# A change to a kernel

A Trainium2 kernel in Tile. Each change is traced through the code before it is run; then its result is given, and at the end why.

## The inputs

From the reference program:

~~~python
D_MODEL = 1024
BATCH = 1
SEQ = 256
DEPTH = 1
GRID_W = 64
CTX_LEN = 256
MLA_HEADS = 8
MLA_Q_RANK = 256
MLA_KV_RANK = 256
MLA_NOPE = 64
MLA_ROPE = 32
MLA_V = 64
MLA_SCALE = (MLA_NOPE + MLA_ROPE) ** -0.5
Q_BLOCK = 128
RET_HEADS = 4
RET_DK = 128
RET_DV = 128
RET_CHUNK = 128
D_FF = 2816
CONV_WIDTH = 3
ROPE_BASE = 10000.0
EPS = 1e-6
MLA_WIDTH = MLA_HEADS * MLA_V
RET_WIDTH = RET_HEADS * RET_DV
MIX_WIDTH = MLA_WIDTH + RET_WIDTH
IN_SIZES = (MLA_Q_RANK, MLA_KV_RANK, MLA_ROPE, RET_HEADS * RET_DK, RET_HEADS * RET_DK, RET_WIDTH, RET_WIDTH)
IN_SPLITS = tuple(int(v) for v in np.cumsum(IN_SIZES)[:-1])
IN_COLS = int(sum(IN_SIZES))
CHUNK = 64
D_MIX = D_MODEL
SWA_HEAD_DIM = 64
SWA_HEADS = (D_MIX // 2) // SWA_HEAD_DIM
SWA_KV_HEADS = 2
SWA_WIDTH = SWA_HEADS * SWA_HEAD_DIM
SWA_KV_WIDTH = SWA_KV_HEADS * SWA_HEAD_DIM
WINDOW = 128
WINDOW_CHUNKS = WINDOW // CHUNK
HGRN_HEAD_DIM = 128
HGRN_WIDTH = D_MIX - SWA_WIDTH
D_IN = sum(IN_SIZES_2)
MEM_LEN = 256
def setup_inputs(seed=0):
    out = dict(first_inputs(seed))
    for name, value in second_inputs(seed + 1).items():
        if name != "x":
            out[name + "_2"] = value
    return out
def setup_inputs(seed=0):
    import zlib
    import numpy as np
    out = dict(_drawn_inputs(seed))
    spreads = {}
    factors = {'g_norm1': 7.161,
     'g_q': 8.0,
     'g_kv': 8.0,
     'g_ret': 8.0,
     'g_norm2': 6.408,
     'conv_b': 6.005,
     'sinks_2': 64.0,
     'hgrn_lb_2': 5.966}
    for name, (base, spread) in spreads.items():
        noise = np.random.default_rng([zlib.crc32(name.encode()), seed]).standard_normal(out[name].shape)
        drawn = base * np.exp(spread * noise) if base else spread * noise
        out[name] = __import__('jax').numpy.asarray(drawn.astype(out[name].dtype))
    for name, factor in factors.items():
        out[name] = (out[name] * factor).astype(out[name].dtype)
    return out
~~~

## The kernel

This version passes the check below. Parts that the changes do not touch are left out, as marked.

~~~python
import math
from contextlib import ExitStack, nullcontext
import numpy as np
import concourse.bass as bass
import concourse.tile as tile
from concourse import mybir
F32 = mybir.dt.float32
F32R = mybir.dt.float32r
BF16 = mybir.dt.bfloat16
U32 = mybir.dt.uint32
AF = mybir.ActivationFunctionType
ALU = mybir.AluOpType
AX = mybir.AxisListType
PSUM = bass.MemoryType.PSUM
P = 128
T = 256
D = 1024
KD = D // P
FF = 2816
KF = FF // P
EPS = 1e-6
LAG = 6
GPS = [(g, k) for g in (2, 4, 3, 5) for k in range(8)]
PR = {}
FM_COLS = {}
_o = 0
for _n, _w in (("c", 8), ("c_ctx", 8), ("g_norm1", 8), ("g_norm2", 8), ("g_q", 2), ("g_kv", 2),
               ("conv0", 44), ("conv1", 44), ("conv2", 44), ("conv_b", 44), ("g_mem", 8),
               ("g_mix_pre", 8), ("g_x_pre", 8), ("g_ffn_pre", 8), ("lb0", 4), ("lb1", 4), ("b_sc1", 8)):
    FM_COLS[_n] = (_o, _o + _w)
    _o += _w
NFM = _o
ROW_COLS = {}
_o = 0
for _n, _w in (("g_ret", 512), ("onorm", 128), ("sinks", 8), ("ret_decay", 8), ("g_final", 1024),
               ("g_mix_post", 1024), ("g_x_post", 1024), ("g_ffn_post", 1024), ("b_ada", 6144)):
    ROW_COLS[_n] = (_o, _o + _w)
    _o += _w
NROW = _o
CST = {}
_o = 0
for _n, _w in (("ident", 128), ("mcos", 64), ("msin", 64), ("rcos", 128), ("rsin", 256), ("wexp", 4),
               ("rpos", 384), ("rneg", 384), ("ipos", 256)):
    CST[_n] = (_o, _o + _w)
# ... lines 45 to 53 left out
def body(tc, A, out):
    nc = tc.nc
    es = ExitStack()
    with es:
        _body(nc, tc, A, out, es)
def _body(nc, tc, A, out, es):
    pool = lambda name, bufs=1, **kw: es.enter_context(tc.tile_pool(name=name, bufs=bufs, **kw))
    hp = lambda n: tc.high_priority(offset=PR[n]) if PR.get(n) else nullcontext()
    def prio(n):
        def wrap(f):
            def g(*a, **k):
                with hp(n):
                    return f(*a, **k)
            return g
        return wrap
    cp = pool("cp")
    ps = pool("ps", space=PSUM)
    sm = pool("sm", bufs=3)
    per = pool("per")
    def acc_tile():
        return ps.tile([P, 512], F32, tag="acc", name="acc", bufs=4)
    def tr_tile():
        return ps.tile([P, 512], F32, tag="tr", name="tr", bufs=2)
    def at_tile():
        return ps.tile([P, 512], F32, tag="at", name="at", bufs=2)
    def small(w=1, tag="sm", bufs=None):
        kw = {} if bufs is None else {"bufs": bufs}
        return sm.tile([P, w], F32, tag=f"{tag}{w}", name=f"{tag}{w}", **kw)
    fm = cp.tile([P, NFM], F32, name="fm")
    nc.sync.dma_start(fm, A["fm"])
    FM = lambda n, i=None: (fm[:, FM_COLS[n][0]:FM_COLS[n][1]] if i is None
                            else fm[:, FM_COLS[n][0] + i:FM_COLS[n][0] + i + 1])
    def bc_row(dst, name, a=0, b=None):
        o, e = ROW_COLS[name]
        e = e if b is None else o + b
        o = o + a
        nc.sync.dma_start(dst, A["rows"][0:1, o:e].broadcast_to([P, e - o]))
    mhalf = cp.tile([P, 8], F32, name="mhalf")
    nc.vector.memset(mhalf, -0.5)
    ones = cp.tile([P, P], F32, name="ones")
    nc.vector.memset(ones, 1.0)
    ident = cp.tile([P, P], F32, name="ident")
    nc.sync.dma_start(ident, A["cst1"][:, 0:128])
    junk = cp.tile([P, 512], BF16, name="junk")
    def finish_rstd(ss, n, w=1, mul=None):
        r = small(w, "rs")
        nc.gpsimd.tensor_scalar(out=r, in0=ss, scalar1=1.0 / n, scalar2=EPS, op0=ALU.mult, op1=ALU.add)
        nc.gpsimd.tensor_tensor(out=r, in0=r, in1=mhalf[:, 0:w], op=ALU.pow)
        return r
    def rms(parts, n):
        parts = [p[:, i:min(i + 512, p.shape[-1])] for p in parts for i in range(0, p.shape[-1], 512)]
        ss = small(len(parts), "ss")
        for i, a in enumerate(parts):
            w = a.shape[-1]
            nc.scalar.activation(junk[:, 0:w], a, AF.Square, accum_out=ss[:, i:i + 1])
        if len(parts) > 1:
            s1 = small(1, "ss")
            nc.vector.tensor_tensor(out=s1, in0=ss[:, 0:1], in1=ss[:, 1:2], op=ALU.add)
            ss = s1
        return finish_rstd(ss, n)
    def split_from(h, l, src):
        nc.scalar.copy(h, src)
        nc.vector.tensor_tensor(out=l, in0=src, in1=h.bitcast(F32), op=ALU.subtract)
    def transpose_split(src, dh, dl, nblk):
        for b in range(0, nblk, 4):
            m = min(4, nblk - b)
            t = tr_tile()
            for j in range(m):
                nc.tensor.transpose(t[:, j * P:(j + 1) * P], src[:, (b + j) * P:(b + j + 1) * P], ident)
            tv = t[:, 0:m * P].rearrange("p (j n) -> p j n", j=m)
            split_from(dh[:, b:b + m, :], dl[:, b:b + m, :], tv)
    class Xt:
        def __init__(self, pl, tag, nk, n, bufs):
            self.h = pl.tile([P, nk, n], F32R, tag=tag + "h", name=tag + "h", bufs=bufs)
            self.l = pl.tile([P, nk, n], F32R, tag=tag + "l", name=tag + "l", bufs=bufs)
        def half(self, t):
            return self.h[:, :, t * P:(t + 1) * P], self.l[:, :, t * P:(t + 1) * P]
    def mm3(accs, xh, xl, wh, wl, first, last):
        for i, a in enumerate(accs):
            nc.tensor.matmul(a, lhsT=xh, rhs=wh[i], start=first, stop=False)
        for i, a in enumerate(accs):
            nc.tensor.matmul(a, lhsT=xh, rhs=wl[i], start=False, stop=False)
        for i, a in enumerate(accs):
            nc.tensor.matmul(a, lhsT=xl, rhs=wh[i], start=False, stop=last)
    class Weights:
        def __init__(self, pl, nraw, nsplit):
            self.base, self.nraw, self.nsplit = pl, nraw, nsplit
            self.ext, self.next, self.n = None, 0, 0
        def extend(self, pl, nsplit):
            self.ext, self.next, self.n = pl, nsplit, 0
        def raw(self):
            return self.base.tile([P, 1024], F32, tag="raw", name="raw", bufs=self.nraw)
        def pair(self):
            n = self.n
            self.n += 1
            late = self.ext is not None and (n // self.next) % 2
            pl, tag, bufs = (self.ext, "x", self.next) if late else (self.base, "w", self.nsplit)
            return [pl.tile([P, 1024], F32R, tag=tag + c, name=tag + c, bufs=bufs) for c in "hl"]
        def unit(self, ap, nk, width, gains=None):
            n = nk * width
            raw = self.raw()
# ... lines 155 to 172 left out
    class Unit:
        def __init__(self, W, ap, ks, width, gain=None):
            self.W, self.ap, self.ks, self.width, self.gain = W, ap, ks, width, gain
            self.t = None
        def get(self):
            if self.t is None:
                g = None if self.gain is None else [FM(self.gain, k) for k in self.ks]
                self.t = self.W().unit(self.ap, len(self.ks), self.width, g)
            return self.t
    def units_for(W, w, c0, width, K, gain=None):
        nk = max(1, min(K, 1024 // width))
        res = []
        for k in range(0, K, nk):
            res.append(Unit(W, w[k * P:(k + nk) * P, c0:c0 + width], list(range(k, k + nk)), width, gain))
        return res
    def gemm_unit(accs, xs, u, K):
        wh, wl = u.get()
        for j, k in enumerate(u.ks):
            o = j * u.width
            step = u.width if u.width <= 512 else 512
            whs = [wh[:, o + i:o + i + step] for i in range(0, u.width, step)]
            wls = [wl[:, o + i:o + i + step] for i in range(0, u.width, step)]
            mm3(accs, xs[0][:, k, :], xs[1][:, k, :], whs, wls, k == 0, k == K - 1)
    xr = [per.tile([P, D], F32, name=f"xr{t}") for t in range(2)]
    KV = lambda shape, dt=F32: per.tile(list(shape), dt, tag="kv", name="kv", bufs=4)
    kTm = [KV((P, 4, T)) for _ in range(2)]
    vm = [KV((P, D)) for _ in range(2)]
    A2 = per.tile([P, 8], F32, name="A2")
    B2 = per.tile([P, 8], F32, name="B2")
    XT = lambda: Xt(per, "xT", 8, T, 2)
    bct = lambda: per.tile([P, D], F32, tag="bc", name="bc", bufs=2)
    WP = Weights(pool("wp"), 5, 4)
    W = lambda: WP
    silc = cp.tile([P, 8, 2], F32, name="silc")
    nc.scalar.activation(silc.rearrange("p k s -> p s k"), fm[:, 0:16].rearrange("p (s k) -> p s k", s=2), AF.Silu)
    with ExitStack() as e1:
        p1 = lambda name, bufs=1: e1.enter_context(tc.tile_pool(name=name, bufs=bufs))
        s = p1("s1")
        S8 = lambda shape=(P, 8, T), dt=F32: s.tile(list(shape), dt, tag="s8", name="s8", bufs=4)
        S4 = lambda shape=(P, 1024), dt=F32: s.tile(list(shape), dt, tag="s4", name="s4", bufs=9)
        S2 = lambda shape=(P, 512), dt=F32: s.tile(list(shape), dt, tag="s2", name="s2", bufs=5)
        S1 = lambda shape=(P, 256), dt=F32: s.tile(list(shape), dt, tag="s1k", name="s1k", bufs=3)
        c1 = s.tile([P, NC1 - 128], F32, name="c1")
        C1 = lambda n: c1[:, CST[n][0] - 128:CST[n][1] - 128]
        memr = []
        for t in range(2):
            m = S4()
            nc.sync.dma_start(m, A["mem"][t * P:(t + 1) * P, :])
            memr.append(m)
        memT_h = S8(dt=F32R)
        memT_l = S8(dt=F32R)
        for t in range(2):
            r = rms([memr[t]], D)
            mn = S4()
            nc.scalar.activation(mn, memr[t], AF.Copy, scale=r)
            transpose_split(mn, memT_h[:, :, t * P:(t + 1) * P], memT_l[:, :, t * P:(t + 1) * P], 8)
        def ada_acc(g, eng=None):
            a = S4()
            nc.gpsimd.memset(a, 0.0)
            o = ROW_COLS["b_ada"][0] + g * 1024
            nc.sync.dma_start(a[0:1, :], A["rows"][0:1, o:o + 1024])
            return a
        def ada_unit(g, k, accs):
            raw = W().raw()
            nc.sync.dma_start(raw, A["w_ada"][k * P:(k + 1) * P, g * 1024:(g + 1) * 1024])
            if (g, k) in GPS:
                a, off = accs[0]
                nc.scalar.activation(raw, raw, AF.Copy, scale=silc[:, k, off:off + 1])
                nc.gpsimd.tensor_tensor(out=a, in0=a, in1=raw, op=ALU.add)
                return
            for a, off in accs:
                nc.vector.scalar_tensor_tensor(out=a, in0=raw, scalar=silc[:, k, off:off + 1], in1=a,
                                               op0=ALU.mult, op1=ALU.add)
        def ada_fm(acc, dst):
            for b in range(0, 8, 4):
                t = tr_tile()
                for j in range(4):
                    nc.tensor.matmul(t[:, j:j + 1], lhsT=acc[:, (b + j) * P:(b + j + 1) * P], rhs=ones[:, 0:1],
                                     start=True, stop=True)
                nc.vector.tensor_copy(dst[:, b:b + 4], t[:, 0:4])
        def ada_bc(acc, dst):
            for i in range(2):
                t = tr_tile()
                nc.tensor.matmul(t, lhsT=ones, rhs=acc[:, i * 512:(i + 1) * 512], start=True, stop=True)
                nc.scalar.copy(dst[:, i * 512:(i + 1) * 512], t)
        def scale_gain(dst, sc, gname):
            nc.vector.scalar_tensor_tensor(out=dst, in0=sc, scalar=1.0, in1=FM(gname), op0=ALU.add, op1=ALU.mult)
        acc0 = [ada_acc(0), ada_acc(0)]
        mem_steps = []
        for g in range(2):
            st = {}
            def k_step(u, i, g=g, st=st):
                if i == 0:
                    st["acc"] = [acc_tile(), acc_tile()]
                wh, wl = u.get()
                for j, k in enumerate(u.ks):
                    for wt, xt, fl in ((wh, memT_h, 0), (wh, memT_l, 1), (wl, memT_h, 2)):
                        for b in range(4):
                            nc.tensor.matmul(st["acc"][b // 2][:, (b % 2) * T:(b % 2 + 1) * T],
                                             lhsT=wt[:, j * 512 + b * P:j * 512 + (b + 1) * P],
                                             rhs=xt[:, k, :], start=k == 0 and fl == 0 and b % 2 == 0,
                                             stop=k == 7 and fl == 2, skip_group_check=True)
                if i == 3:
                    for b in range(2):
# ... lines 277 to 280 left out
        for g in range(2):
            st = {}
            def v_step(u, i, g=g, st=st):
                if i == 0:
                    st["acc"] = [acc_tile(), acc_tile()]
                for t in range(2):
                    sl = slice(t * P, (t + 1) * P)
                    gemm_unit([st["acc"][t]], (memT_h[:, :, sl], memT_l[:, :, sl]), u, 8)
                    if i == 3:
                        nc.scalar.copy(vm[t][:, g * 512:(g + 1) * 512], st["acc"][t])
            for i, u in enumerate(units_for(W, A["wv_x"], g * 512, 512, 8, "g_mem")):
                mem_steps.append(lambda u=u, i=i, f=v_step: f(u, i))
        xnT = S8()
        cnT = S8()
        @prio("nt")
        def norm_T(src, dst, t):
            r = rms([src], D)
            n = S4()
            nc.scalar.activation(n, src, AF.Copy, scale=r)
            for b in range(0, 8, 4):
                tt = tr_tile()
                for j in range(4):
                    nc.tensor.transpose(tt[:, j * P:(j + 1) * P], n[:, (b + j) * P:(b + j + 1) * P], ident)
                nc.scalar.copy(dst[:, b:b + 4, t * P:(t + 1) * P], tt.rearrange("p (j n) -> p j n", j=4))
        sc_ps = [at_tile() for _ in range(2)]
        def ada_pe(k):
            raw = W().raw()
            nc.sync.dma_start(raw, A["w_ada"][k * P:(k + 1) * P, 1024:2048])
            for i in range(2):
                nc.tensor.matmul(sc_ps[i][0:2, :], lhsT=silc[:, k, :], rhs=raw[:, i * 512:(i + 1) * 512],
                                 start=k == 0, stop=k == 7)
        n_mem = 0
        for i in range(16):
            if i == 3:
                for t in range(2):
                    nc.sync.dma_start(xr[t], A["x"][t * P:(t + 1) * P, :])
            if i == 6:
                ctxr = []
                for t in range(2):
                    m = S4()
                    nc.sync.dma_start(m, A["ctx"][t * P:(t + 1) * P, :])
                    ctxr.append(m)
            if i == 8:
                nc.sync.dma_start(c1, A["cst1"][:, 128:NC1])
            if i % 2 == 1:
                ada_unit(0, i // 2, [(acc0[0], 0), (acc0[1], 1)])
            else:
                ada_pe(i // 2)
            if i % 3 != 2 and n_mem < 10:
                mem_steps[n_mem]()
                n_mem += 1
            if i == 6:
                for t in range(2):
                    norm_T(xr[t], xnT, t)
            if i == 9:
                for t in range(2):
                    norm_T(ctxr[t], cnT, t)
        scr = S4((2, 1024))
        for i in range(2):
            nc.scalar.copy(scr[:, i * 512:(i + 1) * 512], sc_ps[i][0:2, :])
        sct = tr_tile()
        for k in range(8):
            nc.tensor.transpose(sct[:, 2 * k:2 * k + 2], scr[:, k * P:(k + 1) * P], ident[0:2, 0:2])
        sc1 = small(16, "sc1", 1)
        for i in range(2):
            nc.vector.tensor_tensor(out=sc1[:, i * 8:i * 8 + 8], in0=sct[:, 0:16].rearrange("p (k s) -> p k s", s=2)[:, :, i],
                                    in1=FM("b_sc1"), op=ALU.add)
        @prio("mod")
        def mod_split(xnT, acc_sh, sc, nm):
            sh = small(8, "mod" + nm, 1)
            ada_fm(acc_sh, sh)
            scale_gain(sc, sc, "g_norm1")
            X = XT()
            for k in range(8):
                if k % 2:
                    nc.scalar.activation(xnT[:, k, :], xnT[:, k, :], AF.Identity, scale=sc[:, k:k + 1],
                                         bias=sh[:, k:k + 1])
                else:
                    nc.vector.tensor_scalar(out=xnT[:, k, :], in0=xnT[:, k, :], scalar1=sc[:, k:k + 1],
                                            scalar2=sh[:, k:k + 1], op0=ALU.mult, op1=ALU.add)
                if k % 4 == 3:
                    q = slice(k - 3, k + 1)
                    split_from(X.h[:, q, :], X.l[:, q, :], xnT[:, q, :])
            return X
        hx = mod_split(xnT, acc0[0], sc1[:, 0:8], "x")
        for i in range(10, 16):
            mem_steps[i]()
        rdec = cp.tile([P, 8], F32, name="rdec")
        bc_row(rdec, "ret_decay")
        lg = cp.tile([P, 8], F32, name="lg")
        nc.scalar.activation(lg, rdec, AF.Exp)
        nc.vector.tensor_scalar(out=lg, in0=lg, scalar1=-1.0, scalar2=None, op0=ALU.mult)
        wst = cp.tile([P, 2, 2, 4], F32, name="wst")
# ... lines 374 to 377 left out
        nc.scalar.activation(wst, wst, AF.Exp)
        rqT = S4((P, 4, T))
        rkT = S4((P, 4, T))
        vx = S4((P, 2, 512))
        vc = S4((P, 2, 512))
        kcf = S4((P, 2, 512))
        kcb = S4((P, 2, 512))
        ada_queue = [(g, k) for g in (2, 4, 3, 5) for k in range(8)]
        ada_cur = {}
        gt1 = bct()
        gt2 = bct()
        def ada_tick(n=1):
            for _ in range(n):
                if not ada_queue:
                    return
                g, k = ada_queue.pop(0)
                if k == 0:
                    ada_cur[g] = ada_acc(g)
                ada_unit(g, k, [(ada_cur[g], 0)])
                if k == 7:
                    a = ada_cur[g]
                    if g == 2:
                        ada_bc(a, gt1)
                    elif g == 5:
                        ada_bc(a, gt2)
                    elif g == 3:
                        ada_fm(a, B2)
                    else:
                        ada_fm(a, A2)
                        scale_gain(A2, A2, "g_norm2")
        def proj(c0, width, toks, ticks=(1, 0), mid=None):
            us = units_for(W, A["w_in"], c0, width, 8)
            accs = [[acc_tile()] for _ in toks]
            for i, u in enumerate(us):
                for a, xs in zip(accs, toks):
                    gemm_unit([a[0][:, 0:width]], xs, u, 8)
                ada_tick(ticks[i % 2])
                if i == 1 and mid is not None:
                    mid()
            return [a[0] for a in accs]
        TX = [hx.half(0), hx.half(1)]
        hc = []
        @prio("rope")
        def ret_rope(acc, t, dstT):
            t1 = S2()
            t2 = S2()
            av = acc.rearrange("p (h s n) -> p h s n", h=4, s=2)
            t1v = t1.rearrange("p (h s n) -> p (h s) n", h=4, s=2)
            t2v = t2.rearrange("p (h s n) -> p h s n", h=4, s=2)
            cosb = C1("rcos")[:, t * 64:(t + 1) * 64].unsqueeze(1).broadcast_to([P, 8, 64])
            nc.vector.tensor_tensor(out=t1v, in0=acc.rearrange("p (h n) -> p h n", h=8), in1=cosb, op=ALU.mult)
            for sd in range(2):
                sn = C1("rsin")[:, t * 128 + sd * 64:t * 128 + (sd + 1) * 64].unsqueeze(1).broadcast_to([P, 4, 64])
                nc.vector.tensor_tensor(out=t2v[:, :, sd, :], in0=av[:, :, 1 - sd, :], in1=sn, op=ALU.mult)
            nc.vector.tensor_tensor(out=t1, in0=t1, in1=t2, op=ALU.add)
            tt = tr_tile()
            for h in range(4):
                nc.tensor.transpose(tt[:, h * P:(h + 1) * P], t1[:, h * P:(h + 1) * P], ident)
            nc.scalar.copy(dstT[:, :, t * P:(t + 1) * P], tt.rearrange("p (h n) -> p h n", h=4))
        accs = proj(544, 512, TX, mid=lambda: hc.append(mod_split(cnT, acc0[1], sc1[:, 8:16], "c")))
        TC = [hc[0].half(0), hc[0].half(1)]
        for t in range(2):
            ret_rope(accs[t], t, rqT)
        us = units_for(W, A["w_in"], 0, 544, 8)
        aq = [acc_tile() for _ in range(2)]
        akv = [acc_tile() for _ in range(2)]
        akc = [at_tile() for _ in range(2)]
        for u in us:
            wh, wl = u.get()
            k = u.ks[0]
            for t in range(2):
                xh, xl = TX[t][0][:, k, :], TX[t][1][:, k, :]
                mm3([aq[t][:, 0:256], akv[t][:, 0:288]], xh, xl, [wh[:, 0:256], wh[:, 256:544]],
                    [wl[:, 0:256], wl[:, 256:544]], k == 0, k == 7)
            for t in range(2):
                xh, xl = TC[t][0][:, k, :], TC[t][1][:, k, :]
                mm3([akc[t][:, 0:288]], xh, xl, [wh[:, 256:544]], [wl[:, 256:544]], k == 0, k == 7)
            ada_tick()
        cqT_h = S2((P, 2, T), F32R)
        cqT_l = S2((P, 2, T), F32R)
        ckT_h = S4((P, 2, 512), F32R)
        ckT_l = S4((P, 2, 512), F32R)
        rq_rs = []
        kpe = s.tile([P, 4, 32], F32, name="kpe")
        for t in range(2):
            cq = S1()
            nc.scalar.copy(cq, aq[t][:, 0:256])
            r = small(1, "rq", 2)
            ss = small(1, "ss")
            nc.scalar.activation(junk[:, 0:256], aq[t][:, 0:256], AF.Square, accum_out=ss)
            nc.gpsimd.tensor_scalar(out=r, in0=ss, scalar1=1.0 / 256, scalar2=EPS, op0=ALU.mult, op1=ALU.add)
            nc.gpsimd.tensor_tensor(out=r, in0=r, in1=mhalf[:, 0:1], op=ALU.pow)
            rq_rs.append(r)
            transpose_split(cq, cqT_h[:, :, t * P:(t + 1) * P], cqT_l[:, :, t * P:(t + 1) * P], 2)
        def rope32(dst, src, t, nh):
            cb = C1("mcos")[:, t * 32:(t + 1) * 32]
            sb = C1("msin")[:, t * 32:(t + 1) * 32]
            t1 = S1((P, nh, 32))
            t2 = S1((P, nh, 2, 2, 8))
            nc.vector.tensor_tensor(out=t1, in0=src, in1=cb.unsqueeze(1).broadcast_to([P, nh, 32]), op=ALU.mult)
            sv = src.rearrange("p h (r s e) -> p h r s e", r=2, s=2)
            sn = sb.rearrange("p (r s e) -> p r s e", r=2, s=2)
            for sd in range(2):
                nc.vector.tensor_tensor(out=t2[:, :, :, sd, :], in0=sv[:, :, :, 1 - sd, :],
                                        in1=sn[:, :, sd, :].unsqueeze(1).broadcast_to([P, nh, 2, 8]), op=ALU.mult)
            nc.vector.tensor_tensor(out=dst, in0=t1, in1=t2.rearrange("p h r s e -> p h (r s e)"), op=ALU.add)
# ... lines 484 to 545 left out
        SC = 96.0 ** -0.5
        O_TILE = tr_tile
        @prio("mla")
        def mla_half(t):
            o = O_TILE()
            sums = small(8, "sums")
            for h in range(8):
                sc = at_tile()
                nc.tensor.matmul(sc, lhsT=qTa[0:96, h, t * P:(t + 1) * P], rhs=kTa[h // 4][0:96, h % 4, :],
                                 start=True, stop=True)
                mx = small(1, "mx")
                nc.vector.tensor_reduce(out=mx, in_=sc, axis=AX.X, op=ALU.max)
                nc.vector.tensor_scalar(out=mx, in0=mx, scalar1=-SC, scalar2=None, op0=ALU.mult)
                pr = S2()
                nc.scalar.activation(pr, sc, AF.Exp, scale=SC, bias=mx, accum_out=sums[:, h:h + 1])
                tt = tr_tile()
                for j in range(4):
                    nc.tensor.transpose(tt[:, j * P:(j + 1) * P], pr[:, j * P:(j + 1) * P], ident)
                pT = S2()
                if h % 2:
                    nc.scalar.copy(pT, tt)
                else:
                    nc.vector.tensor_copy(pT, tt)
                for j in range(4):
                    nc.tensor.matmul(o[:, h * 64:(h + 1) * 64], lhsT=pT[:, j * P:(j + 1) * P],
                                     rhs=vkv[:, j, h * 64:(h + 1) * 64], start=j == 0, stop=j == 3)
            rc = small(8, "rc")
            nc.vector.reciprocal(rc, sums)
            os_ = S2()
            nc.vector.tensor_tensor(out=os_.rearrange("p (h e) -> p h e", h=8), in0=o.rearrange("p (h e) -> p h e", h=8),
                                    in1=rc.unsqueeze(2).broadcast_to([P, 8, 64]), op=ALU.mult)
            transpose_split(os_, oX.h[:, 0:4, t * P:(t + 1) * P], oX.l[:, 0:4, t * P:(t + 1) * P], 4)
        mla_half(0)
        accs = proj(1056, 512, TX + TC, (2, 1))
        for t in range(2):
            ret_rope(accs[t], t, rkT)
        for t in range(2):
            for d, dst in ((0, kcf), (1, kcb)):
                nc.vector.tensor_tensor(out=dst[:, t, :].rearrange("p (h e) -> p h e", h=4),
                                        in0=accs[2 + t].rearrange("p (h e) -> p h e", h=4),
                                        in1=wst[:, d, t, :].unsqueeze(2).broadcast_to([P, 4, P]), op=ALU.mult)
        accs = proj(1568, 512, TX + TC, (2, 1))
        for t in range(2):
            nc.scalar.copy(vx[:, t, :], accs[t])
        for t in range(2):
            nc.scalar.copy(vc[:, t, :], accs[2 + t])
        mla_half(1)
        KS = 128.0 ** -0.5
        yn = S4((P, 2, 512))
        cr = S4()
        nc.sync.dma_start(cr, A["cst1"][:, NC1:NCST1])
        ipos = cr[:, 768:1024]
        for h in range(4):
            hs = slice(h * P, (h + 1) * P)
            st = at_tile()
            for d, kc_ in ((0, kcf), (1, kcb)):
                for jc in range(2):
                    nc.tensor.matmul(st[:, d * P:(d + 1) * P], lhsT=kc_[:, jc, hs], rhs=vc[:, jc, hs],
                                     start=jc == 0, stop=jc == 1)
            sts = S1()
            nc.scalar.copy(sts, st[:, 0:256])
            qf = S1()
            qb = S1()
            nc.scalar.activation(qf, ipos, AF.Exp, scale=lg[:, h:h + 1])
            nc.vector.tensor_scalar(out=qb, in0=ipos, scalar1=-1.0, scalar2=float(T + 1), op0=ALU.mult, op1=ALU.add)
            nc.scalar.activation(qb, qb, AF.Exp, scale=lg[:, 4 + h:5 + h])
            nc.vector.tensor_tensor(out=qf, in0=qf, in1=rqT[:, h, :], op=ALU.mult)
# ... lines 613 to 615 left out
            nc.vector.scalar_tensor_tensor(out=ds_, in0=cr[:, 0:384], scalar=lg[:, h:h + 1], in1=ds_,
                                           op0=ALU.mult, op1=ALU.add)
            nc.scalar.activation(ds_, ds_, AF.Exp)
            at = at_tile()
            for jc in range(2):
                nc.tensor.matmul(at[:, jc * T:(jc + 1) * T], lhsT=rkT[:, h, jc * P:(jc + 1) * P], rhs=rqT[:, h, :],
                                 start=True, stop=True)
            aw = S2((P, 2, T))
            for jc in range(2):
                o = 128 - 128 * jc
                nc.vector.tensor_tensor(out=aw[:, jc, :], in0=at[:, jc * T:(jc + 1) * T],
                                        in1=ds_[:, o:o + T], op=ALU.mult)
            yp = acc_tile()
            bn = small(12, "bn", 2)
            mv = small(4, "mv", 2)
            for t in range(2):
                ts_ = slice(t * P, (t + 1) * P)
                y = yp[:, ts_]
                nc.tensor.matmul(y, lhsT=aw[:, 0, ts_], rhs=vx[:, 0, hs], start=True, stop=False)
                nc.tensor.matmul(y, lhsT=aw[:, 1, ts_], rhs=vx[:, 1, hs], start=False, stop=False)
                nc.tensor.matmul(y, lhsT=qf[:, ts_], rhs=sts[:, 0:P], start=False, stop=False)
                nc.tensor.matmul(y, lhsT=qb[:, ts_], rhs=sts[:, P:2 * P], start=False, stop=True)
            for t in range(2):
                nc.vector.bn_stats(out=bn[:, t * 6:t * 6 + 6], in_=yp[:, t * P:(t + 1) * P])
                nc.vector.bn_aggr(out=mv[:, t * 2:t * 2 + 2], in_=bn[:, t * 6:t * 6 + 6])
            rs = small(2, "grs", 2)
            nc.gpsimd.tensor_scalar(out=rs, in0=mv.rearrange("p (h s) -> p h s", s=2)[:, :, 1], scalar1=KS * KS,
                                    scalar2=EPS, op0=ALU.mult, op1=ALU.add)
            nc.gpsimd.tensor_tensor(out=rs, in0=rs, in1=mhalf[:, 0:2], op=ALU.pow)
            nc.gpsimd.tensor_scalar(out=rs, in0=rs, scalar1=KS, scalar2=None, op0=ALU.mult)
            for t in range(2):
                nc.vector.tensor_scalar(out=yn[:, t, hs], in0=yp[:, t * P:(t + 1) * P], scalar1=mv[:, 2 * t:2 * t + 1],
                                        scalar2=rs[:, t:t + 1], op0=ALU.subtract, op1=ALU.mult)
        gret = S2()
        bc_row(gret, "g_ret")
        accs = proj(2080, 512, TX, (2, 2))
        for t in range(2):
            gate = S2()
            nc.scalar.activation(gate, accs[t], AF.Silu)
            nc.vector.tensor_tensor(out=gate, in0=gate, in1=gret, op=ALU.mult)
            nc.vector.tensor_tensor(out=yn[:, t, :], in0=yn[:, t, :], in1=gate, op=ALU.mult)
            transpose_split(yn[:, t, :], oX.h[:, 4:8, t * P:(t + 1) * P], oX.l[:, 4:8, t * P:(t + 1) * P], 4)
        ada_tick(100)
    WP.extend(pool("wx"), 4)
    s2 = pool("s2")
    G4 = lambda shape=(P, 1024), dt=F32: s2.tile(list(shape), dt, tag="g4", name="g4", bufs=11)
    S2 = lambda shape=(P, 512), dt=F32: s2.tile(list(shape), dt, tag="t2", name="t2", bufs=3)
    c2 = s2.tile([P, NCST2], F32, name="c2")
    nc.sync.dma_start(c2, A["cst2"])
    C2 = lambda n: c2[:, CST2[n][0]:CST2[n][1]]
    shared = {}
    def once(name, f):
        if name not in shared:
            shared[name] = f()
        return shared[name]
    def drive(gens, lag):
        g0, g1 = gens
        n = 0
        live0 = live1 = True
        while live0 or live1:
            if live0:
                live0 = next(g0, "end") != "end"
            n += 1
            if live1 and (n > lag or not live0):
                live1 = next(g1, "end") != "end"
    def gemm(units, xs, K, nacc, width=512):
        accs = [acc_tile() for _ in range(nacc)]
        for u in units:
            gemm_unit([a[:, 0:width] for a in accs], xs, u, K)
            yield
        return accs
# ... lines 687 to 690 left out
        accs = yield from gemm(wout_units, oX.half(t), 8, 2)
# ... lines 692 to 715 left out
    drive([seg1(0), seg1(1)], LAG)
    def conv_block(acc, f, dst):
        nc.scalar.activation(dst, acc, AF.Identity, scale=FM("conv1", f), bias=FM("conv_b", f))
        nc.vector.scalar_tensor_tensor(out=dst[:, 1:T], in0=acc[:, 0:T - 1], scalar=FM("conv0", f),
                                       in1=dst[:, 1:T], op0=ALU.mult, op1=ALU.add)
        nc.vector.scalar_tensor_tensor(out=dst[:, 0:T - 1], in0=acc[:, 1:T], scalar=FM("conv2", f),
                                       in1=dst[:, 0:T - 1], op0=ALU.mult, op1=ALU.add)
    def ffn_up(g):
        width = 512 if g < 5 else 256
# ... lines 725 to 727 left out
        for part, dst in ((0, ya), (1, yg)):
# ... lines 729 to 751 left out
    def ffn_down(u, t, hT, accs):
        k = u.ks[0]
        hh, hl = hT[k // 4]
        sl = slice(t * P, (t + 1) * P)
        wh, wl = u.get()
        mm3(accs, hh[:, k % 4, sl], hl[:, k % 4, sl], [wh[:, 0:512], wh[:, 512:1024]],
            [wl[:, 0:512], wl[:, 512:1024]], k == 0, k == KF - 1)
# ... lines 759 to 778 left out
    def bc_once(name):
        if name not in bcs:
            bcs[name] = bct()
            bc_row(bcs[name], name)
        return bcs[name]
    onb = s2.tile([P, P], F32, name="onb")
    bc_row(onb, "onorm")
    snk = s2.tile([P, 8], F32, name="snk")
    bc_row(snk, "sinks")
    lbd = cp.tile([P, 8], F32, name="lbd")
    l0, l1 = FM("lb0"), FM("lb1")
    lmx = cp.tile([P, 4], F32, name="lmx")
# ... lines 791 to 796 left out
    lb = cp.tile([P, 4], F32, name="lb")
    lbm = cp.tile([P, 4], F32, name="lbm")
    nc.vector.tensor_tensor(out=lb, in0=lbd[:, 0:4], in1=lmx, op=ALU.mult)
    nc.vector.tensor_scalar(out=lbm, in0=lb, scalar1=-1.0, scalar2=1.0, op0=ALU.mult, op1=ALU.add)
    ATs = s2.tile([P, 512], F32, name="ATs")
    nc.gpsimd.memset(ATs, 0.0)
    def pair():
        g4 = G4()
        return g4[:, 0:512], g4[:, 512:1024]
    @prio("pn")
    def post_norm(t, accs, gname):
        r = rms(accs, D)
        g = bc_once(gname)
        for i in range(2):
            c = slice(i * 512, (i + 1) * 512)
            tmp = S2()
            nc.vector.scalar_tensor_tensor(out=tmp, in0=accs[i], scalar=r, in1=g[:, c], op0=ALU.mult, op1=ALU.mult)
            nc.vector.tensor_tensor(out=xr[t][:, c], in0=xr[t][:, c], in1=tmp, op=ALU.add)
    def state():
        a, b = G4(), G4()
        return ([a[:, 0:512], a[:, 512:1024], b[:, 0:512]], b[:, 512:768],
                b[:, 768:1024].rearrange("p (c n) -> p c n", c=2))
# ... lines 819 to 849 left out
        nc.scalar.activation(ks, d1, AF.Exp, scale=-1.0)
# ... lines 851 to 864 left out
        at = at_tile()
# ... lines 866 to 913 left out
    def hgrn3(t, yh, gh):
        ts_ = slice(t * P, (t + 1) * P)
        nc.vector.tensor_tensor(out=yh, in0=yh, in1=gh, op=ALU.mult)
        yX = once("yX", XT)
        transpose_split(yh, yX.h[:, 4:8, ts_], yX.l[:, 4:8, ts_], 4)
# ... lines 919 to 933 left out
        sums = small(8, "sums")
# ... lines 935 to 990 left out
        sums = small(4, "xsum")
# ... lines 992 to 1029 left out
        accs = dacc[t]
# ... lines 1031 to 1070 left out
        accs = yield from gemm(ones_w2["w_out"], shared["yX"].half(t), 8, 2)
# ... lines 1072 to 1076 left out
        accs = yield from gemm(ones_w2["wq"], u2.half(t), 8, 2)
        yield from xattn(t, accs, r)
        accs = yield from gemm(ones_w2["wo"], shared["oxX"].half(t), 8, 2)
# ... lines 1080 to 1099 left out
        accs = [acc_tile() for _ in range(2)]
# ... lines 1101 to 1110 left out
    def ang(p, dim):
        inv = (f(10000.0) ** (-np.arange(0, dim, 2, dtype=f) / f(dim))).astype(f)
        return (p.astype(f)[:, None] * inv[None, :]).astype(f)
# ... lines 1114 to 1136 left out
def _layout(I):
    g = lambda n: np.asarray(I[n])
    fmv = lambda a: a.reshape(-1, P).T
    lb = g("hgrn_lb_2")
    cw = g("conv_w")[0]
    fm = {"c": g("c"), "c_ctx": g("c_ctx"), "g_norm1": g("g_norm1"), "g_norm2": g("g_norm2"), "g_q": g("g_q"),
          "g_kv": g("g_kv"), "conv0": cw[0], "conv1": cw[1], "conv2": cw[2], "conv_b": g("conv_b"),
          "g_mem": g("g_mem_2"), "g_mix_pre": g("g_mix_pre_2"), "g_x_pre": g("g_x_pre_2"),
          "g_ffn_pre": g("g_ffn_pre_2"), "lb0": lb[0], "lb1": lb[1], "b_sc1": g("b_ada")[0, 1024:2048]}
    order = np.array([0, 4, 1, 5, 2, 6, 3, 7])
    rows = {"g_ret": g("g_ret"), "onorm": g("hgrn_onorm_2"), "sinks": g("sinks_2"),
            "ret_decay": g("ret_decay"), "g_final": g("g_final"), "g_mix_post": g("g_mix_post_2"),
            "g_x_post": g("g_x_post_2"), "g_ffn_post": g("g_ffn_post_2"), "b_ada": g("b_ada")}
    w_in2 = g("w_in_2")[0]
    qa = w_in2[:, :512].reshape(D, 8, 64)[:, order].reshape(D, 512)
    w_in2 = np.concatenate([qa, w_in2[:, 512:]], 1)
    ukv = g("w_ukv")[0].reshape(256, 8, 2, 64).transpose(0, 2, 1, 3).reshape(256, 1024)
    c1, c2 = _constants()
    arrays = {
        "fm": np.concatenate([fmv(fm[n]) for n in FM_COLS], 1),
        "rows": np.concatenate([rows[n].reshape(1, -1) for n in ROW_COLS], 1),
        "cst1": c1, "cst2": c2,
        "x": g("x")[0], "ctx": g("ctx")[0], "mem": g("mem_2")[0], "w_ada": g("w_ada")[0], "w_in": g("w_in")[0],
        "w_uq": g("w_uq")[0], "w_ukv": ukv, "w_out": g("w_out")[0], "w_up": g("w_up")[0], "w_down": g("w_down")[0],
        "w_in_2": w_in2, "w_out_2": g("w_out_2")[0], "wq_x": g("wq_x_2")[0], "wk_x": g("wk_x_2")[0], "wv_x": g("wv_x_2")[0],
# ... lines 1162 to 1164 left out
def kernel(**inputs):
# ... lines 1166 to 1170 left out
    for name, a in _layout(inputs).items():
        arrays[f"in_{name}_dram"] = a
        aps[name] = nc.dram_tensor(f"in_{name}_dram", a.shape, mybir.dt.from_np(a.dtype), kind="ExternalInput").ap()
    out = nc.dram_tensor("out_0_dram", (T, D), F32, kind="ExternalOutput").ap()
# ... lines 1175 to 1179 left out
~~~

## The check

Each version is built for the chip and then run in the instruction-level simulator with its race detector on. The run must end, and the outputs must be finite and agree with the reference within bounds. A version can fail by a data race, a semaphore race, a deadlock, NaN or inf, wrong values, a read of memory that it has not written, or a refusal by the build. The simulator fills memory that was never written with NaN and refuses most reads of bytes that still belong to an earlier tile. Tile gives a tile its slot at its first write; tiles of one tag take their slots in the order in which the code first writes them, while other ready work may be reordered; a deadlock over slots is found when the kernel is built.

## Change 1, to the kernel above

~~~diff
--- before.py
+++ after.py
@@ -20,20 +20,19 @@
 KF = FF // P
 EPS = 1e-6
 LAG = 6
-GPS = [(g, k) for g in (2, 4, 3, 5) for k in range(8)]
 PR = {}
 FM_COLS = {}
 _o = 0
 for _n, _w in (("c", 8), ("c_ctx", 8), ("g_norm1", 8), ("g_norm2", 8), ("g_q", 2), ("g_kv", 2),
                ("conv0", 44), ("conv1", 44), ("conv2", 44), ("conv_b", 44), ("g_mem", 8),
-               ("g_mix_pre", 8), ("g_x_pre", 8), ("g_ffn_pre", 8), ("lb0", 4), ("lb1", 4), ("b_sc1", 8)):
+               ("g_mix_pre", 8), ("g_x_pre", 8), ("g_ffn_pre", 8), ("lb0", 4), ("lb1", 4), ("b_sh1", 8), ("b_sc1", 8), ("b_sh2", 8), ("b_sc2", 8)):
     FM_COLS[_n] = (_o, _o + _w)
     _o += _w
 NFM = _o
 ROW_COLS = {}
 _o = 0
 for _n, _w in (("g_ret", 512), ("onorm", 128), ("sinks", 8), ("ret_decay", 8), ("g_final", 1024),
-               ("g_mix_post", 1024), ("g_x_post", 1024), ("g_ffn_post", 1024), ("b_ada", 6144)):
+               ("g_mix_post", 1024), ("g_x_post", 1024), ("g_ffn_post", 1024), ("b_gt1", 1024), ("b_gt2", 1024)):
     ROW_COLS[_n] = (_o, _o + _w)
     _o += _w
 NROW = _o
@@ -203,8 +202,6 @@
     bct = lambda: per.tile([P, D], F32, tag="bc", name="bc", bufs=2)
     WP = Weights(pool("wp"), 5, 4)
     W = lambda: WP
-    silc = cp.tile([P, 8, 2], F32, name="silc")
-    nc.scalar.activation(silc.rearrange("p k s -> p s k"), fm[:, 0:16].rearrange("p (s k) -> p s k", s=2), AF.Silu)
     with ExitStack() as e1:
         p1 = lambda name, bufs=1: e1.enter_context(tc.tile_pool(name=name, bufs=bufs))
         s = p1("s1")
@@ -213,6 +210,10 @@
         S2 = lambda shape=(P, 512), dt=F32: s.tile(list(shape), dt, tag="s2", name="s2", bufs=5)
         S1 = lambda shape=(P, 256), dt=F32: s.tile(list(shape), dt, tag="s1k", name="s1k", bufs=3)
         c1 = s.tile([P, NC1 - 128], F32, name="c1")
+        silc = s.tile([P, 8, 32], F32, name="silc")
+        nc.vector.memset(silc, 0.0)
+        nc.scalar.activation(silc[:, :, 0:2].rearrange("p k s -> p s k"), fm[:, 0:16].rearrange("p (s k) -> p s k", s=2),
+                             AF.Silu)
         C1 = lambda n: c1[:, CST[n][0] - 128:CST[n][1] - 128]
         memr = []
         for t in range(2):
@@ -226,38 +227,41 @@
             mn = S4()
             nc.scalar.activation(mn, memr[t], AF.Copy, scale=r)
             transpose_split(mn, memT_h[:, :, t * P:(t + 1) * P], memT_l[:, :, t * P:(t + 1) * P], 8)
-        def ada_acc(g, eng=None):
-            a = S4()
-            nc.gpsimd.memset(a, 0.0)
-            o = ROW_COLS["b_ada"][0] + g * 1024
-            nc.sync.dma_start(a[0:1, :], A["rows"][0:1, o:o + 1024])
-            return a
-        def ada_unit(g, k, accs):
+        def ada_unit(g, k, acc):
             raw = W().raw()
             nc.sync.dma_start(raw, A["w_ada"][k * P:(k + 1) * P, g * 1024:(g + 1) * 1024])
-            if (g, k) in GPS:
-                a, off = accs[0]
-                nc.scalar.activation(raw, raw, AF.Copy, scale=silc[:, k, off:off + 1])
-                nc.gpsimd.tensor_tensor(out=a, in0=a, in1=raw, op=ALU.add)
-                return
-            for a, off in accs:
-                nc.vector.scalar_tensor_tensor(out=a, in0=raw, scalar=silc[:, k, off:off + 1], in1=a,
-                                               op0=ALU.mult, op1=ALU.add)
-        def ada_fm(acc, dst):
-            for b in range(0, 8, 4):
-                t = tr_tile()
-                for j in range(4):
-                    nc.tensor.matmul(t[:, j:j + 1], lhsT=acc[:, (b + j) * P:(b + j + 1) * P], rhs=ones[:, 0:1],
-                                     start=True, stop=True)
-                nc.vector.tensor_copy(dst[:, b:b + 4], t[:, 0:4])
+            for q in range(4):
+                nc.tensor.matmul(acc[32 * q:32 * q + 32, 0:256], lhsT=silc[:, k, :], rhs=raw[:, q * 256:(q + 1) * 256],
+                                 start=k == 0, stop=k == 7)
+        sel = s.tile([P, 4, P], F32, name="sel")
+        nc.gpsimd.memset(sel, 0.0)
+        for q in range(4):
+            nc.gpsimd.memset(sel[32 * q:32 * q + 1, q, :], 1.0)
+        def ada_rows(acc):
+            rows = S1()
+            nc.scalar.copy(rows, acc[:, 0:256])
+            return rows
+        def ada_fm(acc, bias, dst, ns=1):
+            rows = ada_rows(acc)
+            t = tr_tile()
+            for b in range(2):
+                nc.tensor.transpose(t[:, b * P:(b + 1) * P], rows[:, b * P:(b + 1) * P], ident)
+            tv = t[:, 0:256].rearrange("p (b q n) -> p n q b", b=2, q=4)
+            for i in range(ns):
+                nc.vector.tensor_tensor(out=dst[:, 8 * i:8 * i + 8].rearrange("p (q b) -> p q b", b=2), in0=tv[:, i, :, :],
+                                        in1=FM(bias).rearrange("p (q b) -> p q b", b=2), op=ALU.add)
         def ada_bc(acc, dst):
+            rows = ada_rows(acc)
             for i in range(2):
                 t = tr_tile()
-                nc.tensor.matmul(t, lhsT=ones, rhs=acc[:, i * 512:(i + 1) * 512], start=True, stop=True)
-                nc.scalar.copy(dst[:, i * 512:(i + 1) * 512], t)
+                for j in range(2):
+                    nc.tensor.matmul(t[:, j * 256:(j + 1) * 256], lhsT=sel[:, 2 * i + j, :], rhs=rows,
+                                     start=True, stop=True)
+                d = dst[:, i * 512:(i + 1) * 512]
+                nc.vector.tensor_tensor(out=d, in0=d, in1=t, op=ALU.add)
         def scale_gain(dst, sc, gname):
             nc.vector.scalar_tensor_tensor(out=dst, in0=sc, scalar=1.0, in1=FM(gname), op0=ALU.add, op1=ALU.mult)
-        acc0 = [ada_acc(0), ada_acc(0)]
+        ada0 = [at_tile(), at_tile()]
         mem_steps = []
         for g in range(2):
             st = {}
@@ -302,13 +306,6 @@
                 for j in range(4):
                     nc.tensor.transpose(tt[:, j * P:(j + 1) * P], n[:, (b + j) * P:(b + j + 1) * P], ident)
                 nc.scalar.copy(dst[:, b:b + 4, t * P:(t + 1) * P], tt.rearrange("p (j n) -> p j n", j=4))
-        sc_ps = [at_tile() for _ in range(2)]
-        def ada_pe(k):
-            raw = W().raw()
-            nc.sync.dma_start(raw, A["w_ada"][k * P:(k + 1) * P, 1024:2048])
-            for i in range(2):
-                nc.tensor.matmul(sc_ps[i][0:2, :], lhsT=silc[:, k, :], rhs=raw[:, i * 512:(i + 1) * 512],
-                                 start=k == 0, stop=k == 7)
         n_mem = 0
         for i in range(16):
             if i == 3:
@@ -322,10 +319,7 @@
                     ctxr.append(m)
             if i == 8:
                 nc.sync.dma_start(c1, A["cst1"][:, 128:NC1])
-            if i % 2 == 1:
-                ada_unit(0, i // 2, [(acc0[0], 0), (acc0[1], 1)])
-            else:
-                ada_pe(i // 2)
+            ada_unit(1 - i % 2, i // 2, ada0[1 - i % 2])
             if i % 3 != 2 and n_mem < 10:
                 mem_steps[n_mem]()
                 n_mem += 1
@@ -335,21 +329,14 @@
             if i == 9:
                 for t in range(2):
                     norm_T(ctxr[t], cnT, t)
-        scr = S4((2, 1024))
+        sh1 = small(16, "sh1", 1)
+        sc1 = small(16, "sc1", 1)
+        ada_fm(ada0[1], "b_sc1", sc1, 2)
+        ada_fm(ada0[0], "b_sh1", sh1, 2)
         for i in range(2):
-            nc.scalar.copy(scr[:, i * 512:(i + 1) * 512], sc_ps[i][0:2, :])
-        sct = tr_tile()
-        for k in range(8):
-            nc.tensor.transpose(sct[:, 2 * k:2 * k + 2], scr[:, k * P:(k + 1) * P], ident[0:2, 0:2])
-        sc1 = small(16, "sc1", 1)
-        for i in range(2):
-            nc.vector.tensor_tensor(out=sc1[:, i * 8:i * 8 + 8], in0=sct[:, 0:16].rearrange("p (k s) -> p k s", s=2)[:, :, i],
-                                    in1=FM("b_sc1"), op=ALU.add)
+            scale_gain(sc1[:, 8 * i:8 * i + 8], sc1[:, 8 * i:8 * i + 8], "g_norm1")
         @prio("mod")
-        def mod_split(xnT, acc_sh, sc, nm):
-            sh = small(8, "mod" + nm, 1)
-            ada_fm(acc_sh, sh)
-            scale_gain(sc, sc, "g_norm1")
+        def mod_split(xnT, sh, sc):
             X = XT()
             for k in range(8):
                 if k % 2:
@@ -362,7 +349,7 @@
                     q = slice(k - 3, k + 1)
                     split_from(X.h[:, q, :], X.l[:, q, :], xnT[:, q, :])
             return X
-        hx = mod_split(xnT, acc0[0], sc1[:, 0:8], "x")
+        hx = mod_split(xnT, sh1[:, 0:8], sc1[:, 0:8])
         for i in range(10, 16):
             mem_steps[i]()
         rdec = cp.tile([P, 8], F32, name="rdec")
@@ -382,36 +369,41 @@
         vc = S4((P, 2, 512))
         kcf = S4((P, 2, 512))
         kcb = S4((P, 2, 512))
-        ada_queue = [(g, k) for g in (2, 4, 3, 5) for k in range(8)]
-        ada_cur = {}
         gt1 = bct()
         gt2 = bct()
-        def ada_tick(n=1):
-            for _ in range(n):
-                if not ada_queue:
-                    return
-                g, k = ada_queue.pop(0)
-                if k == 0:
-                    ada_cur[g] = ada_acc(g)
-                ada_unit(g, k, [(ada_cur[g], 0)])
-                if k == 7:
-                    a = ada_cur[g]
-                    if g == 2:
-                        ada_bc(a, gt1)
-                    elif g == 5:
-                        ada_bc(a, gt2)
-                    elif g == 3:
-                        ada_fm(a, B2)
-                    else:
-                        ada_fm(a, A2)
-                        scale_gain(A2, A2, "g_norm2")
-        def proj(c0, width, toks, ticks=(1, 0), mid=None):
+        bc_row(gt1, "b_gt1")
+        bc_row(gt2, "b_gt2")
+        def ada_done(g, acc):
+            if g == 2:
+                ada_bc(acc, gt1)
+            elif g == 5:
+                ada_bc(acc, gt2)
+            elif g == 3:
+                ada_fm(acc, "b_sh2", B2)
+            else:
+                ada_fm(acc, "b_sc2", A2)
+                scale_gain(A2, A2, "g_norm2")
+        class Ada:
+            def __init__(self, g, mk):
+                self.g, self.mk, self.k, self.acc = g, mk, 0, None
+            def tick(self, n=1):
+                for _ in range(n):
+                    if self.k == 8:
+                        return
+                    if self.k == 0:
+                        self.acc = self.mk()
+                    ada_unit(self.g, self.k, self.acc)
+                    self.k += 1
+                    if self.k == 8:
+                        ada_done(self.g, self.acc)
+        def proj(c0, width, toks, ada=None, mid=None):
             us = units_for(W, A["w_in"], c0, width, 8)
             accs = [[acc_tile()] for _ in toks]
             for i, u in enumerate(us):
                 for a, xs in zip(accs, toks):
                     gemm_unit([a[0][:, 0:width]], xs, u, 8)
-                ada_tick(ticks[i % 2])
+                if ada is not None:
+                    ada.tick(2)
                 if i == 1 and mid is not None:
                     mid()
             return [a[0] for a in accs]
@@ -434,7 +426,7 @@
             for h in range(4):
                 nc.tensor.transpose(tt[:, h * P:(h + 1) * P], t1[:, h * P:(h + 1) * P], ident)
             nc.scalar.copy(dstT[:, :, t * P:(t + 1) * P], tt.rearrange("p (h n) -> p h n", h=4))
-        accs = proj(544, 512, TX, mid=lambda: hc.append(mod_split(cnT, acc0[1], sc1[:, 8:16], "c")))
+        accs = proj(544, 512, TX, mid=lambda: hc.append(mod_split(cnT, sh1[:, 8:16], sc1[:, 8:16])))
         TC = [hc[0].half(0), hc[0].half(1)]
         for t in range(2):
             ret_rope(accs[t], t, rqT)
@@ -452,7 +444,6 @@
             for t in range(2):
                 xh, xl = TC[t][0][:, k, :], TC[t][1][:, k, :]
                 mm3([akc[t][:, 0:288]], xh, xl, [wh[:, 256:544]], [wl[:, 256:544]], k == 0, k == 7)
-            ada_tick()
         cqT_h = S2((P, 2, T), F32R)
         cqT_l = S2((P, 2, T), F32R)
         ckT_h = S4((P, 2, 512), F32R)
@@ -576,7 +567,7 @@
                                     in1=rc.unsqueeze(2).broadcast_to([P, 8, 64]), op=ALU.mult)
             transpose_split(os_, oX.h[:, 0:4, t * P:(t + 1) * P], oX.l[:, 0:4, t * P:(t + 1) * P], 4)
         mla_half(0)
-        accs = proj(1056, 512, TX + TC, (2, 1))
+        accs = proj(1056, 512, TX + TC, Ada(2, at_tile))
         for t in range(2):
             ret_rope(accs[t], t, rkT)
         for t in range(2):
@@ -584,7 +575,7 @@
                 nc.vector.tensor_tensor(out=dst[:, t, :].rearrange("p (h e) -> p h e", h=4),
                                         in0=accs[2 + t].rearrange("p (h e) -> p h e", h=4),
                                         in1=wst[:, d, t, :].unsqueeze(2).broadcast_to([P, 4, P]), op=ALU.mult)
-        accs = proj(1568, 512, TX + TC, (2, 1))
+        accs = proj(1568, 512, TX + TC, Ada(4, at_tile))
         for t in range(2):
             nc.scalar.copy(vx[:, t, :], accs[t])
         for t in range(2):
@@ -592,6 +583,7 @@
         mla_half(1)
         KS = 128.0 ** -0.5
         yn = S4((P, 2, 512))
+        a3 = Ada(3, tr_tile)
         cr = S4()
         nc.sync.dma_start(cr, A["cst1"][:, NC1:NCST1])
         ipos = cr[:, 768:1024]
@@ -625,6 +617,7 @@
                 o = 128 - 128 * jc
                 nc.vector.tensor_tensor(out=aw[:, jc, :], in0=at[:, jc * T:(jc + 1) * T],
                                         in1=ds_[:, o:o + T], op=ALU.mult)
+            a3.tick(2)
             yp = acc_tile()
             bn = small(12, "bn", 2)
             mv = small(4, "mv", 2)
@@ -648,14 +641,13 @@
                                         scalar2=rs[:, t:t + 1], op0=ALU.subtract, op1=ALU.mult)
         gret = S2()
         bc_row(gret, "g_ret")
-        accs = proj(2080, 512, TX, (2, 2))
+        accs = proj(2080, 512, TX, Ada(5, at_tile))
         for t in range(2):
             gate = S2()
             nc.scalar.activation(gate, accs[t], AF.Silu)
             nc.vector.tensor_tensor(out=gate, in0=gate, in1=gret, op=ALU.mult)
             nc.vector.tensor_tensor(out=yn[:, t, :], in0=yn[:, t, :], in1=gate, op=ALU.mult)
             transpose_split(yn[:, t, :], oX.h[:, 4:8, t * P:(t + 1) * P], oX.l[:, 4:8, t * P:(t + 1) * P], 4)
-        ada_tick(100)
     WP.extend(pool("wx"), 4)
     s2 = pool("s2")
     G4 = lambda shape=(P, 1024), dt=F32: s2.tile(list(shape), dt, tag="g4", name="g4", bufs=11)
@@ -1142,11 +1134,13 @@
     fm = {"c": g("c"), "c_ctx": g("c_ctx"), "g_norm1": g("g_norm1"), "g_norm2": g("g_norm2"), "g_q": g("g_q"),
           "g_kv": g("g_kv"), "conv0": cw[0], "conv1": cw[1], "conv2": cw[2], "conv_b": g("conv_b"),
           "g_mem": g("g_mem_2"), "g_mix_pre": g("g_mix_pre_2"), "g_x_pre": g("g_x_pre_2"),
-          "g_ffn_pre": g("g_ffn_pre_2"), "lb0": lb[0], "lb1": lb[1], "b_sc1": g("b_ada")[0, 1024:2048]}
+          "g_ffn_pre": g("g_ffn_pre_2"), "lb0": lb[0], "lb1": lb[1], "b_sh1": g("b_ada")[0, 0:1024], "b_sc1": g("b_ada")[0, 1024:2048],
+          "b_sh2": g("b_ada")[0, 3072:4096], "b_sc2": g("b_ada")[0, 4096:5120]}
     order = np.array([0, 4, 1, 5, 2, 6, 3, 7])
     rows = {"g_ret": g("g_ret"), "onorm": g("hgrn_onorm_2"), "sinks": g("sinks_2"),
             "ret_decay": g("ret_decay"), "g_final": g("g_final"), "g_mix_post": g("g_mix_post_2"),
-            "g_x_post": g("g_x_post_2"), "g_ffn_post": g("g_ffn_post_2"), "b_ada": g("b_ada")}
+            "g_x_post": g("g_x_post_2"), "g_ffn_post": g("g_ffn_post_2"), "b_gt1": g("b_ada")[0, 2048:3072],
+            "b_gt2": g("b_ada")[0, 5120:6144]}
     w_in2 = g("w_in_2")[0]
     qa = w_in2[:, :512].reshape(D, 8, 64)[:, order].reshape(D, 512)
     w_in2 = np.concatenate([qa, w_in2[:, 512:]], 1)
~~~

### Trace

1. The hunks, in order.
- `GPS` is removed. `FM_COLS` gains three biases, so NFM = 284. `b_ada` in `rows` becomes `b_gt1`, `b_gt2`.
- `silc` moves from `cp` to `s1` as [128,8,32], memset to 0, with Silu written into columns 0:2.
- The new `ada_unit` issues four fp32 matmuls per k into `acc[32q:32q+32, 0:256]`. New `sel` is [128,4,128]. `ada_rows` uses tag `s1k`; `ada_fm` and `ada_bc` use tag `tr`.
- `ada0` is two `at` tiles; `sc_ps`, `ada_pe`, `scr` and `sct` are removed.
- New `sh1`; `scale_gain` is hoisted out of `mod_split`.
- `gt1` and `gt2` (tag `bc`) are preloaded by DMA. Class `Ada` replaces the queue.
- Groups 2, 4, 5 accumulate in `at` during `proj`; group 3 accumulates in `tr` during the retention loop.
- `_layout` slices `b_ada`.

2. Do the indices give the old values? After k = 7, `acc[32q+n, c]` = mod_n[256q+c]. Rows n = 2..31 are zero because of `nc.vector.memset(silc, 0.0)`.
Transposing block b gives `t[p, 128b+32q+n]` = mod_n[256q+128b+p], which is feature chunk k = 2q+b.
`"p (b q n) -> p n q b"` pairs with `"p (q b) -> p q b"` on both `dst` and `FM(bias)`. For q=0, b=1 the chunk is 1; for q=3, b=1 it is 7, features 896+p.
In `ada_bc`, `sel[:, 2i+j, :]` has ones only on partition 32(2i+j). So `t[:, 256j:]` holds mod_0[512i+256j+c] on every partition.
The bias slices 0, 1024, 2048, 3072, 4096, 5120 match g·1024 for g = 0..5. The mapping is exact.

3. Do the trip counts finish each group? In the 16-trip loop, i=0 gives `ada_unit(1, 0, ada0[1])`, i=1 gives `(0, 0, ada0[0])`, i=8 gives `(1, 4)`, i=15 gives `(0, 7)`.
`units_for` at width 512 has nk = 2, so 4 units, and `tick(2)` four times gives 8. `a3.tick(2)` over h = 0..3 also gives 8.
Every `ada_done` fires, so removing `ada_tick(100)` drops no work. `scale_gain` still runs once per half of `sc1`.

4. Who writes before the first read? `nc.scalar.copy(rows, acc[:, 0:256])` reads 128 partitions, and q = 0..3 write them all.
`ada_bc` reads `d` in place; `bc_row(gt1, "b_gt1")` and `bc_row(gt2, "b_gt2")` write those tiles earlier. `sel` is cleared whole before its four rows are set.
The add in `ada_bc` runs on VectorE with one PSUM input, `t`. The `sel` memsets on GpSimd touch SBUF only. The removed blocks held no hand-written waits, since Tile derives them.

5. Do four groups in one bank clear each other? The Trainium skill, "PSUM — Partial Sum Buffer", states that a first matmul clears written-bits over its bank only on the quadrants it writes. Groups in different quadrants are independent.
Each q owns one quadrant, so `start=k == 0` on q=1 leaves the bits of q=0 set.
In `ada_bc` the two matmuls in one bank are both `start=True, stop=True`. The second clears bits, not data, and nothing accumulates afterwards.

6. Is there a cycle over slots?
- `at` (2): `ada0` takes both slots, and the two `ada_fm` calls free them before `akc`. `Ada(2)`, `Ada(4)` and `Ada(5)` each hold one slot inside a `proj` that otherwise takes `acc` and `tr` tiles.
- `tr` (2): `a3.acc` holds one slot through the loop, and the printed loop takes no other until `ada_fm` takes the second at h = 3.
- `s1k` (3): at h = 3, `sts`, `qf` and `qb` are live when `rows = S1()` is written, so `rows` is a fourth tile. The readers that free `sts` are the `y` matmuls. They need `aw`, `vx`, `qf`, `qb` and an `acc` slot, and none of these depends on `rows`. The scheduler may place them first, so the copy is only delayed.
- `bc` (2): both slots are now taken early.
Lines 484 to 545 and 613 to 615 are left out; the printed lines show no cycle.

7. Does SBUF still fit? Bytes per partition while `s1` is open, padded to 32:
- `cp`: fm 1152, mhalf 32, ones 512, ident 512, junk 1024, rdec, lg and wst 128, lb tiles 128, total 3488.
- `per`: 8192 + 16384 + 64 + 32768 + 8192 = 65600.
- `wp`: 5·4096 + 8·4096 = 53248.
- `s1`: s8 32768, s4 36864, s2 10240, s1k 3072, kpe 512, c1 2080, silc 1024, sel 2048, total 88608. The c1 figure takes 516 columns, because `cr` holds the last 1024 constants.
- `sm`, printed tags: 1120.
The sum is 212064. About 208 KiB, about 212,800 bytes, is usable, which leaves about 750 bytes.
The change adds about 3.1 KiB. Small tags and tiles in the left-out lines are uncounted, and the limit is approximate. The printed total fits, with under 1 KiB of margin, so this question stays open.

8. Is each new matmul output legal? `acc[32 * q:32 * q + 32, 0:256]` starts at PSUM partition 0, 32, 64 and 96, with `lhsT=silc[:, k, :]` of 128×32 in fp32. Every printed matmul output of the old version starts at partition 0, so among the printed lines the offsets are new.
The Trainium skill, "TensorE: Matmul & The Clock Gate", states that the output's start partition is the column tile and lists 0/32/64/96 as positions. It also reports a 4×4 packing.
The same page warns that in the table mapping input buses to column groups, quadrant 3 has a hardware bug and is marked not supported. Its column-only packing is measured with three tiles, not four.
The call passes only the sliced output. On q = 3 it targets partitions 96:128, the fourth column group. This occurs at i = 0, in the fourth matmul of the first `ada_unit`.
The page says both things, so this step does not close. The warning falls on exactly this operand.

9. Weighing. Values, first writes, accumulation flags and slots close in steps 2 to 6, so no fault at run time is shown. Two doubts remain, both at build time.
The matmul output at partition 96 ranks first: it is traced earliest and does not depend on the schedule. The SBUF total ranks second, with about 750 bytes of margin and tiles uncounted.
Neither is proven by the printed lines. If the fourth column tile is accepted and the space fits, the version should pass. Together the two doubts make a refusal by the build the likelier result.

Verdict before the run: the build refuses it (chance of passing: 35 in 100).

### Result

The version passed the check.

## Why change 1 passed

A near version failed with a data race:

~~~text
PsumBankConflict: PSUM bank conflict (core 0): PE WRITE(tr_653) and the earlier PE WRITE(tr_653) both use PSUM bank 0, partitions 0-31, and nothing orders them: the earlier instruction is PE instruction #330 and engine PE is only synchronized with PE instructions through #324. PSUM collision: two Tensor Engine matmuls from different row tiles (stationary operands at SBUF partitions 0 and 32, tiling mode 32x128) write the same PSUM bank quadrant (partitions 0-127 and 0-127) without ordering. The PE array runs different row tiles of one tiling mode concurrently; on trn2 this is NRT error 1004 (PSUM_COLLISION) at 4 or more fp32 columns per matmul and silently wrong sums at 1-2 columns.
[cut]
~~~

From that version to this one:

~~~diff
--- before.py
+++ after.py
@@ -234,4 +234,8 @@
                 nc.tensor.matmul(acc[32 * q:32 * q + 32, 0:256], lhsT=silc[:, k, :], rhs=raw[:, q * 256:(q + 1) * 256],
                                  start=k == 0, stop=k == 7)
+        sel = s.tile([P, 4, P], F32, name="sel")
+        nc.gpsimd.memset(sel, 0.0)
+        for q in range(4):
+            nc.gpsimd.memset(sel[32 * q:32 * q + 1, q, :], 1.0)
         def ada_rows(acc):
             rows = S1()
@@ -241,11 +245,10 @@
             rows = ada_rows(acc)
             t = tr_tile()
-            for b in range(8):
-                q = 32 * (b // 2)
-                nc.tensor.transpose(t[:, 2 * b:2 * b + 2], rows[q:q + 2, (b % 2) * P:(b % 2 + 1) * P],
-                                    ident[q:q + 2, q:q + 2])
-            tv = t[:, 0:16].rearrange("p (k s) -> p k s", s=2)
+            for b in range(2):
+                nc.tensor.transpose(t[:, b * P:(b + 1) * P], rows[:, b * P:(b + 1) * P], ident)
+            tv = t[:, 0:256].rearrange("p (b q n) -> p n q b", b=2, q=4)
             for i in range(ns):
-                nc.vector.tensor_tensor(out=dst[:, 8 * i:8 * i + 8], in0=tv[:, :, i], in1=FM(bias), op=ALU.add)
+                nc.vector.tensor_tensor(out=dst[:, 8 * i:8 * i + 8].rearrange("p (q b) -> p q b", b=2), in0=tv[:, i, :, :],
+                                        in1=FM(bias).rearrange("p (q b) -> p q b", b=2), op=ALU.add)
         def ada_bc(acc, dst):
             rows = ada_rows(acc)
@@ -253,6 +256,5 @@
                 t = tr_tile()
                 for j in range(2):
-                    q = 32 * (2 * i + j)
-                    nc.tensor.matmul(t[:, j * 256:(j + 1) * 256], lhsT=ones[q:q + 1, :], rhs=rows[q:q + 1, :],
+                    nc.tensor.matmul(t[:, j * 256:(j + 1) * 256], lhsT=sel[:, 2 * i + j, :], rhs=rows,
                                      start=True, stop=True)
                 d = dst[:, i * 512:(i + 1) * 512]
~~~

The weak place is taking the four quadrants of `rows` back through TensorE into one `tr` bank. The deciding rule is in the Trainium skill, "PSUM — Partial Sum Buffer": different column tiles may use one bank at once, different row tiles may not, and software must order them. The message says the same of row tiles.

The near version transposed `rows[q:q + 2, ...]` with `q = 32 * (b // 2)` into one `t`, so b = 1 and b = 2 read from partitions 0 and 32, as the message reports. It does not name the pair. In program order 16 + 64 + 192 + 24 + 32 = 328 matmuls and transposes precede the first `ada_fm`, so #330 is likely b = 1. Its `ada_bc` had the same pattern with `ones[q:q + 1, :]`; no run shows that one.

Here `nc.tensor.transpose(t[:, b * P:(b + 1) * P], rows[:, b * P:(b + 1) * P], ident)` and `lhsT=sel[:, 2 * i + j, :], rhs=rows` read all 128 partitions from partition 0, so there is one row tile. The kernel before the change used `ident[0:2, 0:2]`, always at partition 0. The outputs `acc[32 * q:32 * q + 32, 0:256]` are column tiles, which is allowed. On the chip: not run.

The trace in hindsight. Step 8 went wrong: "The warning falls on exactly this operand." It left the step open by taking a remark on the bus-select table as a warning against an output at partition 96. The same page says that field sits on the matmul on trn1 and moved on trn2, lists 0/32/64/96 as tile positions, and measures a 4×4 packing, which needs the fourth column group. The build accepted the line; the fourth column tile on the chip is not run.

Step 7's sum recounts to 212064, under about 212,800, so the printed tiles fit; those in the left-out lines were uncounted. Step 9 still counted it toward a refusal and called that "the likelier result", which was wrong: the build found space. Its "about 3.1 KiB" recounts to 3104 bytes, about 3.0 KiB.

No step asked whether TensorE writes sharing a bank come from different row tiles. Step 5 checked only written-bits. The operands `rows`, `ident`, `sel[:, 2 * i + j, :]` and `silc[:, k, :]` all span 128 partitions from 0, which would have closed it.

To carry over. When a change puts several matmuls or transposes into one PSUM tile, check the start partition and height of their SBUF operands. Different column tiles, with outputs on different 32-partition quadrants, may share a bank, but inputs from different row tiles of one tiling mode writing one bank and quadrant need ordering or separate tiles.
